# A change to a kernel

A Trainium2 kernel in raw Bass. Each change is traced through the code before it is run; then its result is given, and at the end why.

## The inputs

From the reference program:

~~~python
D_MODEL = 1024
BATCH = 1
SEQ = 512
DEPTH = 1
CHUNK = 64
EPS = 1e-6
FFN_DIM = 2816
GLA_HEADS = 4
GLA_DK = D_MODEL // 2
GLA_DV = D_MODEL
GLA_HK = GLA_DK // GLA_HEADS
GLA_HV = GLA_DV // GLA_HEADS
GLA_GK_RANK = 16
GLA_GATE_NORM = 16.0
SSM_D_INNER = 2 * D_MODEL
SSM_HEADDIM = 64
SSM_HEADS = SSM_D_INNER // SSM_HEADDIM
SSM_GROUPS = 8
SSM_HPG = SSM_HEADS // SSM_GROUPS
SSM_DSTATE = 128
SSM_CONV = 4
SSM_CONV_DIM = SSM_D_INNER + 2 * SSM_GROUPS * SSM_DSTATE
ATT_HEADS = 16
ATT_HD = D_MODEL // ATT_HEADS
ATT_W = ATT_HEADS * ATT_HD
ATT_LEFT_CHUNKS = 8
ATT_MAX_REL = 256
N_BRANCH = 3
IN_SIZES = (GLA_DK, GLA_DK, GLA_DV, GLA_DV, GLA_GK_RANK, SSM_D_INNER, SSM_CONV_DIM, SSM_HEADS, ATT_W, ATT_W, ATT_W, N_BRANCH * D_MODEL)
N_IN = sum(IN_SIZES)
kernel_name = 'hybrid_gla_ssd_chunkattn_macaron'
F32 = jnp.float32
~~~

The reference program's inputs, by name, type and shape:

~~~text
x: float32 [1, 512, 1024]
ffn1_norm: float32 [1, 1024]
ffn1_w_gate: float32 [1, 1024, 2816]
ffn1_w_up: float32 [1, 1024, 2816]
ffn1_w_down: float32 [1, 2816, 1024]
mix_norm: float32 [1, 1024]
w_in: float32 [1, 1024, 15408]
gla_w_gk: float32 [1, 16, 512]
gla_b_gk: float32 [1, 512]
gla_norm: float32 [1, 256]
ssm_conv_w: float32 [1, 4, 4096]
ssm_conv_b: float32 [1, 4096]
ssm_dt_bias: float32 [1, 32]
ssm_A_log: float32 [1, 32]
ssm_D: float32 [1, 32]
ssm_norm: float32 [1, 2048]
attn_rel_bias: float32 [1, 513, 16]
gate_bias: float32 [1, 3072]
w_branch_gla: float32 [1, 1024, 1024]
w_branch_ssm: float32 [1, 2048, 1024]
w_branch_attn: float32 [1, 1024, 1024]
w_out: float32 [1, 1024, 1024]
ffn2_norm: float32 [1, 1024]
ffn2_w_gate: float32 [1, 1024, 2816]
ffn2_w_up: float32 [1, 1024, 2816]
ffn2_w_down: float32 [1, 2816, 1024]
final_norm: float32 [1024]
~~~

## The kernel

This version passes the check below. Parts that the changes do not touch are left out, as marked.

~~~python
from contextlib import ExitStack
import numpy as np
import concourse.bass as bass
from concourse import mybir
F32 = mybir.dt.float32
F32R = mybir.dt.float32r
ALU = mybir.AluOpType
ACT = mybir.ActivationFunctionType
P = 128
T = 512
D = 1024
KT = D // P
FFN = 2816
FT = FFN // P
TT = T // P
CH = 64
NCH = T // CH
# ... lines 18 to 75 left out
ROUND = {
    "scalar": {
        "conv_begun": 4, "conv_tanh": 4, "x_copied": 1, "b_copied": 1, "decay_exp": 1, "z_tanh": 2,
        "ssm_squares": 4, "ssm_scaled_act": 2, "ssm_hi": 2,
# ... lines 80 to 82 left out
    "vector": {
        "conv_const": 1, "group_const": 1, "group_norm": 1, "seg_ready": 1, "xdt_ready": 1, "xte_ready": 1, "cb_masked": 1,
        "m_ready": 1, "conv_done": 4, "ssm_chain": 13, "ssm_y": 4, "ssm_scaled": 2, "ssm_lo": 2,
# ... lines 86 to 90 left out
    "tensor": {
        "xb_turned": 1, "cb_done": 1, "u_done": 2, "intra_done": 1, "inter_done": 1,
        "ssm_turned": 1,
# ... lines 94 to 98 left out
def after(name, r, j=0):
    return PER[name] * (r + 1) + j + 1
def last(name, r):
    return PER[name] * (r + 1) + PER[name] if not isinstance(r, int) or r >= 0 else PER[name]
def build(nc, a, out):
    ctx = ExitStack()
    with ctx:
# ... lines 106 to 170 left out
        NH = sb("NH", [P, KT, T], F32R)
        NL = sb("NL", [P, KT, T], F32R)
# ... lines 173 to 175 left out
        XT = sb("XT", [P, 2, T], F32, w)
        BT = sb("BT", [P, T], F32, w)
        CT = sb("CT", [P, T], F32, w)
# ... lines 179 to 197 left out
        SS = sb("SS", [P, NCH, 256], F32, w)
        ST = sb("ST", [P, 256], F32, w)
        Y = sb("Y", [P, TT, 256], F32, w)
# ... lines 201 to 213 left out
        GS = sb("GS", [P, NCH, 256], F32, w)
        GO = sb("GO", [P, TT, 256], F32, w)
        EL = sb("EL", [P, NCH], F32, w)
# ... lines 217 to 247 left out
        G = ctx.enter_context(nc.psum_tensor("G", [P, 3, T], F32))
        I01 = ctx.enter_context(nc.psum_tensor("I01", [P, 2 * T], F32))
        I2 = ctx.enter_context(nc.psum_tensor("I2", [P, T], F32))
        I34 = ctx.enter_context(nc.psum_tensor("I34", [P, 2 * T], F32))
        kept_rows = nc.dram_tensor("kept_rows", (2, TT * HS, CH), F32, kind="Internal").ap()
        sems = {}
# ... lines 254 to 257 left out
        split_hi, split_lo, slab_done = sem("split_hi"), sem("split_lo"), sem("slab_done")
# ... lines 259 to 340 left out
        def _(pool):
# ... lines 342 to 366 left out
                pool.wait_ge(norm_var, 4 + half_no)
                cols = slice(2 * half_no, 2 * half_no + 2)
                nc.gpsimd.tensor_tensor(rstd4[:, cols], var4[:, cols], minus_half[:, cols], ALU.pow).then_inc(norm_rstd, 1)
            def norm(k):
                pool.wait_ge(norm_var, k + 1)
                nc.gpsimd.tensor_tensor(rstd4[:, 0:TT], var4[:, 0:TT], minus_half[:, 0:TT], ALU.pow).then_inc(norm_rstd, 1)
            def ssm(g):
                pool.wait_ge(sems["ssm_squares"], last("ssm_squares", g))
                pool.wait_ge(sems["ssm_scaled"], last("ssm_scaled", g - 1))
                pool.wait_ge(sems["ssm_scaled_act"], last("ssm_scaled_act", g - 1))
                inc(nc.gpsimd.tensor_tensor(var4[:, 0:TT], ss4[:], four_eps[:], ALU.add), "ssm_var")
                pool.wait_ge(sems["ssm_var"], after("ssm_var", g))
                inc(nc.gpsimd.tensor_tensor(rstd4[:, 0:TT], var4[:, 0:TT], minus_half[:, 0:TT], ALU.pow), "ssm_rstd")
            def gla(hd):
                pool.wait_ge(sems["gla_var"], after("gla_var", hd))
                inc(nc.gpsimd.tensor_tensor(rstd4[:, 0:TT], var4[:, 0:TT], minus_half[:, 0:TT], ALU.pow), "gla_rstd")
            def ffn(f):
                def tile(ft, t):
                    pool.wait_ge(gate_ready, FT * f + ft + 1)
                    nc.gpsimd.tensor_tensor(hid[:, t, :], hid[:, t, :], rms[:], ALU.mult).then_inc(gate_rms, 1)
                tile(0, 0)
                with pool.Fori(0, FT // 3) as i:
                    for t in range(3):
                        tile(3 * i + t + 1, (t + 1) % 3)
            norm(0)
            pool.wait_ge(wgk_landed, 3 * 16)
            nc.gpsimd.tensor_copy(WGK[:], wgk_raw).then_inc(wgk_split, 1)
            pool.wait_ge(wgk_split, 1)
            nc.gpsimd.tensor_tensor(WGK[32:64, :], wgk_raw[32:64, :], WGK[32:64, :].bitcast(F32),
                                    ALU.subtract).then_inc(wgk_split, 1)
            pool.wait_ge(wgk_split, 2)
            ffn(0)
            norm(1)
            with pool.Fori(0, NG - 1) as i:
                ssm(i)
            ssm(NG - 1)
            pool.wait_ge(sems["ssm_lo"], last("ssm_lo", NG - 1))
            nc.gpsimd.memset(RM[:], 1.0).then_inc(gk_pool, 1)
            pool.wait_ge(gk_pool, 1)
            nc.gpsimd.memset(RM[:].rearrange("p (c t) -> p c t", t=CH)[:, :, 0:1], 0.0).then_inc(gk_pool, 1)
            for hd in range(HG - 1):
                gla(hd)
            k_last = At(W_GLA + 6 * (HG - 1) + 3)
            pool.wait_ge(g_free[k_last.slot], k_last.read)
            for s in range(2):
                nc.gpsimd.memset(bias[0:CH, s, T - CH:T], MASKED).then_inc(bias_masked, 1)
            gla(HG - 1)
            norm(2)
            ffn(1)
            norm_last(0)
            norm_last(1)
        @block.tensor
        def _(pe):
            mm = nc.tensor.matmul
            pe.wait_ge(consts, 1)
            for _ in range(WARM):
                mm(I2[:, 0:P], ones[:], ones[:], start=True, stop=True)
            for name, k in ROUND["tensor"].items():
# ... lines 425 to 441 stand in the diff
                if piece == (4 if fresh else 0):
                    need_slab(n)
                which, k0 = piece // 2, piece % 2 * 4
                W, R = ((WH, RH), (WH, RL), (WL, RH))[which]
                for k in range(k0, k0 + 4):
                    ins = mm(dst, slab(W, n)[:, k * P:(k + 1) * P], R[:, k, :], start=piece == 0 and k == 0,
                             stop=piece == 5 and k == KT - 1)
                if piece == 5:
                    ins.then_inc(slab_done, 1)
            def fm_fresh(dst, n, stage, source=(UH, UL, uh_ready, ul_ready), before=None):
                RH, RL, hi_ready, lo_ready = source
                need_slab(n)
                for k in range(KT):
                    if before is not None and k == KT - 2:
                        before()
                    pe.wait_ge(hi_ready, 8 * stage + k + 1)
                    mm(dst, slab(WH, n)[:, k * P:(k + 1) * P], RH[:, k, :], start=k == 0, stop=False)
                    mm(dst, slab(WL, n)[:, k * P:(k + 1) * P], RH[:, k, :], start=False, stop=False)
                    pe.wait_ge(lo_ready, 8 * stage + k + 1)
                    ins = mm(dst, slab(WH, n)[:, k * P:(k + 1) * P], RL[:, k, :], start=False, stop=k == KT - 1)
                ins.then_inc(slab_done, 1)
            def fm_first(dst, n):
                pe.wait_ge(split_hi, n.value + 1)
                for k in range(AHEAD):
                    pe.wait_ge(uh_ready, k + 1)
                    mm(dst, slab(WH, n)[:, k * P:(k + 1) * P], UH[:, k, :], start=k == 0, stop=False)
                for k in range(AHEAD):
                    pe.wait_ge(ul_ready, k + 1)
                    mm(dst, slab(WH, n)[:, k * P:(k + 1) * P], UL[:, k, :], start=False, stop=False)
                need_slab(n)
                for k in range(AHEAD):
                    mm(dst, slab(WL, n)[:, k * P:(k + 1) * P], UH[:, k, :], start=False, stop=False)
                for k in range(AHEAD, KT):
                    pe.wait_ge(uh_ready, k + 1)
                    mm(dst, slab(WH, n)[:, k * P:(k + 1) * P], UH[:, k, :], start=False, stop=False)
                    mm(dst, slab(WL, n)[:, k * P:(k + 1) * P], UH[:, k, :], start=False, stop=False)
                    pe.wait_ge(ul_ready, k + 1)
                    ins = mm(dst, slab(WH, n)[:, k * P:(k + 1) * P], UL[:, k, :], start=False, stop=k == KT - 1)
                ins.then_inc(slab_done, 1)
            def tm_tile(n, wn, j, thirds=range(3), source=(NH, NL)):
                if j == 0 and thirds[0] == 0:
                    need_slab(n)
                    need_slab(n + 1)
                dst = G[:, (wn + j // 2).slot, (j % 2) * 256:(j % 2 + 1) * 256]
                for which in thirds:
                    U, W = ((source[0], WH), (source[1], WH), (source[0], WL))[which]
                    for k in range(KT):
                        ins = mm(dst, U[:, k, j * P:(j + 1) * P],
                                 slab(W, n + k // 4)[:, (k % 4) * 256:(k % 4 + 1) * 256],
                                 start=which == 0 and k == 0, stop=which == 2 and k == KT - 1)
                if j == TT - 1 and which == 2:
                    ins.then_inc(slab_done, 2)
            def bank_free(wn):
                pe.wait_ge(g_free[wn.slot], wn.free)
            def bank_read(wn):
                pe.wait_ge(g_free[wn.slot], wn.read)
            def norm_total(k):
                pe.wait_ge(acc_updated, RES0 + 8 * k + 8)
# ... lines 500 to 526 left out
            def last_half(half_no, steps):
                n0 = N_DOWN2 + 3 * (KT - 1)
                dst = (I01[:, T:T + 256], I34[:, 0:256])[half_no]
                for c, which in steps:
                    n, (k0, k1) = At(n0 + c), DOWN_K[c]
                    need_slab(n)
                    W, R = ((WH, HH), (WH, HL), (WL, HH))[which]
                    for k in range(k0, k1):
                        ins = mm(dst, slab(W, n)[:, (k - k0) * P:(k - k0 + 1) * P], R[:, k, HALVES[half_no]],
                                 start=(c, which) == (0, 0) and k == 0, stop=(c, which) == (2, 2) and k == k1 - 1)
# ... lines 537 to 543 left out
            def ffn(f):
                n0, nd = (N_FFN1, N_DOWN1) if f == 0 else (N_FFN2, N_DOWN2)
                def tile(ft, n):
                    pe.wait_ge(hid_ready, FT * f + ft + 1)
                    fm(G[:, n.slot, :], n, UH, UL)
                    pe.wait_ge(gate_scaled, FT * f + ft + 1)
                    fm(G[:, (n + 1).slot, :], n + 1, UH, UL)
# ... lines 551 to 557 left out
                if f == 0:
# ... lines 559 to 565 left out
                    fm(I01[:, 0:T], n + 3, UH, UL)
                    fm(I01[:, T:], n + 4, UH, UL)
                    fm(I34[:, T:], n + 5, UH, UL)
# ... lines 569 to 581 left out
                def down(m, t, c, n):
# ... lines 583 to 586 left out
                    blocks(I01[:, t * T:(t + 1) * T], n, *DOWN_K[c], HH, HL, c == 0, c == 2).then_inc(slab_done, 1)
# ... lines 588 to 591 left out
                if f:
                    for c in range(3):
                        down(KT - 2, 0, c, At(nd + 3 * (KT - 2) + c))
                    pe.wait_ge(h_updated, 8 * 2 + KT)
                    steps = [(c, which) for c in range(3) for which in range(3)]
                    last_half(0, steps).then_inc(last_done, 1)
                    last_half(1, steps[:2])
                    first_sums()
                    last_half(1, steps[2:4])
                    spread_half(0)
                    last_half(1, steps[4:]).then_inc(last_done, 1)
            def half(c):
                return slice(CH * (c % 2), CH * (c % 2) + CH)
            def dt_turn():
                bank_read(At(0))
                for j in range(TT):
                    ins = nc.tensor.transpose(I01[:, j * 32:(j + 1) * 32], dtv[LR_ROWS:P, j * P:(j + 1) * P],
                                              ident[LR_ROWS:P, LR_ROWS:P])
                ins.then_inc(dt_pe, 1)
            def dt_sums():
                pe.wait_ge(dt_dve, DA_READY)
                da = SC[:, 0:4, :].rearrange("p j h -> p (j h)")
                mm(I34[:, 0:128], upto_t[:], da, start=True, stop=True)
                mm(I34[:, 128:256], after_r[:].bitcast(F32), da, start=True, stop=True)
                for c in range(NCH):
                    o = (T if c % 2 else 256) + 32 * (c // 2)
                    ins = mm(I34[:, o:o + 32], ones[half(c), :], SC[half(c), c // 2, :], start=True, stop=True)
                ins.then_inc(dt_pe, 1)
            def ssm_turn(g):
                pe.wait_ge(sems["conv_done"], last("conv_done", g))
                pe.wait_ge(sems["ssm_lo"], last("ssm_lo", g - 1))
                pe.wait_ge(sems["cb_masked"], last("cb_masked", g - 1))
                for j in range(TT):
                    for f in range(2):
                        nc.tensor.transpose(I01[:, j * 256 + f * P:j * 256 + (f + 1) * P],
                                            XT[:, f, j * P:(j + 1) * P], ident[:])
                for j in range(TT):
                    ins = nc.tensor.transpose(I2[:, j * P:(j + 1) * P], BT[:, j * P:(j + 1) * P], ident[:])
                inc(ins, "xb_turned")
            def rows_turn():
                pe.wait_ge(dt_act, 7)
                nc.tensor.transpose(I34[:, 0:P], SC[:, 24:28, :].rearrange("p j h -> p (j h)"),
                                    ident[:]).then_inc(rows_turned, 1)
            def ssm_cb_u(g):
                pe.wait_ge(sems["b_copied"], after("b_copied", g))
                for c in range(NCH):
                    ins = mm(I2[half(c), (c // 2) * CH:(c // 2 + 1) * CH], BT[:, c * CH:(c + 1) * CH],
                             CT[:, c * CH:(c + 1) * CH], start=True, stop=True)
                inc(ins, "cb_done")
                pe.wait_ge(sems["xte_ready"], after("xte_ready", g))
                pe.wait_ge(sems["xdt_ready"], after("xdt_ready", g))
                pe.wait_ge(sems["x_copied"], after("x_copied", g))
                for c in range(4):
                    ins = mm(update(c), BK[half(c), c // 2, :], XTE[half(c), c // 2, :],
                             start=True, stop=True)
                inc(ins, "u_done")
                pe.wait_ge(rows_copied, 1)
                pe.wait_ge(sems["ssm_y"], after("ssm_y", g - 1, 0))
                for c in range(4, 7):
# ... lines 651 to 656 stand in the diff
                        for s in (half(0), half(1)):
                            ins = mm(I01[s, j * 256 + rr * CH:j * 256 + (rr + 1) * CH], M[s, j, rr, :],
                                     XDT[s, j, rr * CH:(rr + 1) * CH], start=True, stop=True)
                inc(ins, "intra_done")
# ... lines 661 to 668 stand in the diff
            def turn_back(src, dst, ready, g, done):
                for name in ready:
                    pe.wait_ge(sems[name], last(name, g))
                for f in range(2):
                    for j in range(TT):
# ... lines 674 to 685 stand in the diff
                        bank_free(wn + t)
                        bank_free(wn + t + 1)
                        for j in range(TT):
                            tm_tile(n + t, wn + t, j)
                            between.get(u + j, lambda: None)()
                        t, u = t + 2, u + 4
            def output(n, wn, RH, RL):
                bank_free(wn)
                fm(G[:, wn.slot, :], n, RH, RL)
            def output_half(n, wn, half_no):
                if half_no == 0:
                    bank_free(wn)
                need_slab(n)
                blocks(G[:, wn.slot, :], n, half_no * KT, half_no * KT + KT, SH, SL, half_no == 0,
                       half_no == 1).then_inc(slab_done, 1)
            def output_part(n, wn, k0, k1, RH, RL, begin, end, block0=0):
                for which, (W, R) in enumerate(((WH, RH), (WH, RL), (WL, RH))):
                    for k in range(k0, k1):
                        b = block0 + k - k0
                        ins = mm(G[:, wn.slot, :], slab(W, n)[:, b * P:(b + 1) * P], R[:, k, :],
                                 start=begin and which == 0 and k == k0, stop=end and which == 2 and k == k1 - 1)
                if end:
                    ins.then_inc(slab_done, 1)
            pe.wait_ge(consts, N_CONSTS)
            ffn(0)
            fm_fresh(G[:, 0, :], At(N_SMALL), 1, before=lambda: norm_total(1))
            n, wn = At(N_SSM), At(W_SSM)
            bank_free(wn)
            for piece in range(6):
                fm_piece(G[:, wn.slot, :], n, UH, UL, piece)
                if piece == 0:
                    norm_spread(1)
            bank_free(wn + 1)
            fm(G[:, (wn + 1).slot, :], n + 1, UH, UL)
            dt_turn()
            for t in (2, 3):
                bank_free(wn + t)
                fm(G[:, (wn + t).slot, :], n + t, UH, UL)
            bank_free(wn + 4)
            bank_free(wn + 5)
            for j in range(TT):
                tm_tile(n + 4, wn + 4, j, source=(UH, UL))
            dt_sums()
            pe.wait_ge(uh_ready, 24)
# ... lines 730 to 741 stand in the diff
            ssm_turn(g)
# ... lines 743 to 750 stand in the diff
            turn_back(Y, I01, ("ssm_scaled", "ssm_scaled_act"), g, "ssm_turned")
            need_slab(n + 5)
            output_part(n + 5, wn + 3, KT, 2 * KT - 2, SH, SL, False, False)
            pe.wait_ge(sems["ssm_lo"], last("ssm_lo", NG - 1))
            pe.wait_ge(lr_ready, 1)
            pe.wait_ge(wgk_split, 2)
            for hd in range(HG):
                dst = (I01[:, 0:T], I01[:, T:], I34[:, 0:T], I34[:, T:])[hd]
                ins = mm(dst, WGK[:, hd * P:(hd + 1) * P], LR[:], start=True, stop=True)
            ins.then_inc(gk_pe, 1)
            output_part(n + 4, wn + 1, 2 * KT - 2, 2 * KT, SH, SL, False, True, KT - 2)
            output_part(n + 5, wn + 3, 2 * KT - 2, 2 * KT, SH, SL, False, True, KT - 2)
            with pe.Fori(0, 2) as i:
                for t in range(3):
                    n, wn = At(N_MERGE1 + 6 + 3 * t, i, 9), At(W_MERGE1 + 4 + 2 * t, i, 6)
                    output(n, wn, NH, NL)
                    output_half(n + 1, wn + 1, 0)
                    output_half(n + 2, wn + 1, 1)
            def gla_a(hd):
                pe.wait_ge(sems["gla_qh"], after("gla_qh", hd))
                bank_read(At(W_GLA + 6 * hd + 3))
                for c in range(NCH):
                    ins = mm(I2[half(c), (c // 2) * CH:(c // 2 + 1) * CH], KH[:, c * CH:(c + 1) * CH],
                             QH[:, c * CH:(c + 1) * CH], start=True, stop=True)
                inc(ins, "gla_a_done")
                pe.wait_ge(sems["gla_lo"], last("gla_lo", hd - 1))
                for j in range(TT):
                    ins = nc.tensor.transpose(I34[:, j * P:(j + 1) * P], KT_[:, j * P:(j + 1) * P], ident[:])
                inc(ins, "gla_kt_turned")
            def gla_u(hd):
                pe.wait_ge(sems["gla_kt_copied"], after("gla_kt_copied", hd))
                for s in range(2):
                    bank_read(At(W_GLA + 6 * hd + 1 + s))
                pe.wait_ge(sems["gla_o_ready"], last("gla_o_ready", hd - 1))
                for c in range(4):
                    ins = mm(update(c), KK[half(c), c // 2, :], GV[half(c), c // 2, :],
                             start=True, stop=True)
                inc(ins, "gla_u_done")
                for c in range(4, 7):
                    ins = mm(update(c), KK[half(c), c // 2, :], GV[half(c), c // 2, :],
                             start=True, stop=True)
                inc(ins, "gla_u_done")
            def gla_o(hd):
                pe.wait_ge(sems["gla_a_masked"], after("gla_a_masked", hd))
                pe.wait_ge(sems["gla_chain"], last("gla_chain", hd))
                pe.wait_ge(sems["gla_qt"], after("gla_qt", hd))
                for c in range(NCH):
                    j, s = c // 2, half(c)
                    mm(I01[s, j * 256:(j + 1) * 256], QT[:, c * CH:(c + 1) * CH], GS[:, c, :], start=j % 2 == 0,
                       stop=False, skip_group_check=True)
                for c in range(NCH):
                    j, s = c // 2, half(c)
                    ins = mm(I01[s, j * 256:(j + 1) * 256], GA[s, j, :], GV[s, j, :], start=False, stop=True,
                             skip_group_check=True)
                inc(ins, "gla_o_done")
            GLA_KINDS = ("fm", "tm", "fm", "tm")
            project(At(N_GLA), At(W_GLA), GLA_KINDS, {})
            pe.wait_ge(gk_dve, GK_EVICTED)
            for hd in range(HG - 1):
                project(At(N_GLA + 6 * (hd + 1)), At(W_GLA + 6 * (hd + 1)), GLA_KINDS, {
                    0: lambda: gla_a(hd), 1: lambda: gla_u(hd), 4: lambda: gla_o(hd),
                    8: lambda: turn_back(GO, I34, ("gla_o_ready",), hd, "gla_turned")})
            def att_s(q, f):
# ... lines 814 to 819 left out
                for e, i, which in SCORE_ORDER:
                    if (e, i, which) == (0, 1, 0):
                        pe.wait_ge(sems["att_s_mid"], after("att_s_mid", q, f))
                    Q, K = ((AQH, AKH), (AQL, AKH), (AQH, AKL))[which]
                    h2 = half(e)
                    ins = mm(head_psum(e, P_OFF[i], (i + 1) * P), Q[h2, f, i * P:(i + 1) * P], K[h2, f, 0:(i + 1) * P],
                             start=which == 0, stop=which == 2)
                    if (e, i, which) == (1, 1, 2):
                        inc(ins, "att_s_mid")
                inc(ins, "att_s")
            def turn_blocks(e, blocks):
                for b in blocks:
# ... lines 832 to 856 left out
            def att_pieces(q, begin, end):
                for k in range(begin, end):
                    if q == NQ:
                        merge2_piece(k)
                    elif k < 24:
# ... lines 862 to 864 left out
                        fm_piece(G[:, wn.slot, :], n, NH, NL, k % 6)
# ... lines 866 to 873 left out
            for begin, end, then in (
                    (0, 6, lambda: gla_a(hd)), (6, 10, lambda: gla_u(hd)), (10, 18, lambda: gla_o(hd)),
                    (18, 28, lambda: turn_back(GO, I34, ("gla_o_ready",), hd, "gla_turned"))):
                att_pieces(0, begin, end)
                then()
            att_pieces(0, 28, PIECES)
            BRANCH = ((NH, NL), (GH, GL), (NH, NL), (AH, AL))
# ... lines 881 to 908 left out
            for m in range(1, KT):
                pe.wait_ge(h_updated, 8 + m + 1)
                fm(I01[:, (m % 2) * T:(m % 2 + 1) * T], At(N_OUT + m), MH, ML)
# ... lines 912 to 917 left out
        def _(act):
# ... lines 919 to 926 left out
            def hi(n):
# ... lines 928 to 930 left out
                if n.k >= RING:
                    act.wait_ge(slab_done, n.value - RING + 1)
# ... lines 933 to 1033 left out
            def conv_begin(p, t, n, wn, weights=True):
# ... lines 1035 to 1037 left out
                else:
                    act.wait_ge(slab_done, n.value + 1)
# ... lines 1040 to 1051 left out
            def raw_z(n, wn):
                act.wait_ge(slab_done, n.value + 2)
# ... lines 1054 to 1061 left out
            def z_tanh(p, n, wn):
                act.wait_ge(slab_done, n.value + 2)
# ... lines 1064 to 1067 left out
            def ssm_copy_exp(g, n=None):
# ... lines 1069 to 1076 left out
                act.wait_ge(sems["u_done"], last("u_done", g - 1))
                inc(nc.scalar.copy(BK[:].rearrange("p j c -> p (j c)"), I2[:]), "b_copied")
                if n is not None:
                    hi(n)
            def squares(src, dump, dst, name, g, scale=1.0):
                for j in range(TT):
                    act.wait_ge(sems[name], after(name, g, j - 1))
                    inc(A(dump[:], src(j), ACT.Square, scale=scale, accum_out=dst[:, j:j + 1]), name)
            def ssm_squares(g):
                act.wait_ge(sems["ssm_y"], last("ssm_y", g))
                act.wait_ge(sems["ssm_chain"], last("ssm_chain", g))
                squares(lambda j: Y[:, j, :], ssm_dump, ss4, "ssm_squares", g, 1.0 / 16)
            def ssm_scale(g):
                act.wait_ge(sems["ssm_rstd"], last("ssm_rstd", g))
                for j in range(TT // 2):
                    inc(A(Y[:, j, :], Y[:, j, :], ACT.Copy, scale=rstd4[:, j:j + 1]), "ssm_scaled_act")
            def evict_hi(src, dstH, k0, scale, turned, g, name):
                act.wait_ge(sems[turned], last(turned, g))
                for f in range(2):
                    inc(A(dstH[:, bass.ds(k0 + f, 1), :].rearrange("p a t -> p (a t)"), src[:, f * T:(f + 1) * T],
# ... lines 1097 to 1099 left out
            def gate_tanh(wn, slot, n, col):
                act.wait_ge(slab_done, n.value + 1)
# ... lines 1102 to 1118 left out
            for m in range(KT):
# ... lines 1120 to 1122 left out
                nc.scalar.copy(NH[:, m, :], un[:, m, :]).then_inc(uh_ready, 1)
# ... lines 1124 to 1127 left out
            def ssm_first():
# ... lines 1129 to 1146 left out
                for s in range(2):
                    act.wait_ge(z_scaled, 2 * s + 2)
                    inc(A(Y[:, 2 * s:2 * s + 2, :], ZS[:, 2 * s:2 * s + 2, :], ACT.Tanh, scale=0.5), "z_tanh")
# ... lines 1150 to 1152 left out
            def ssm_round(p, n, wn, inner, not_last=True):
                first = isinstance(p, int) and p == 1
                for t in range(4):
# ... lines 1156 to 1159 left out
                    if t == 0 and not first:
                        ssm_copy_exp(inner, n + 3)
# ... lines 1162 to 1165 left out
                    if t == 3:
                        ssm_squares(inner)
                    conv_tanh(p, t, wn + t)
                ssm_scale(inner)
# ... lines 1170 to 1173 left out
                evict_hi(I01, SH, 2 * inner, ssm_norm_cols, "ssm_turned", inner, "ssm_hi")
# ... lines 1175 to 1191 left out
            evict_hi(I01, SH, 2 * g, ssm_norm_cols, "ssm_turned", g, "ssm_hi")
# ... lines 1193 to 1218 left out
            def gla_proj(p, n, wn, inner):
                act.wait_ge(slab_done, n.value + 1)
# ... lines 1221 to 1223 left out
                if inner is not None:
                    act.wait_ge(sems["gla_kt_turned"], after("gla_kt_turned", inner))
                    inc(nc.scalar.copy(KK[:].rearrange("p j c -> p (j c)"), I34[:, 0:T]), "gla_kt_copied")
                gla_exps(p)
                act.wait_ge(slab_done, n.value + 3)
# ... lines 1229 to 1234 left out
                if inner is not None:
                    gla_squares(inner)
                act.wait_ge(slab_done, n.value + 4)
                hi(n + 6)
                act.wait_ge(slab_done, n.value + 6)
# ... lines 1240 to 1243 left out
                if inner is not None:
                    evict_hi(I34, GH, 2 * inner, gla_norm_cols, "gla_turned", inner, "gla_hi")
# ... lines 1246 to 1258 left out
            def att_out(q, t, n, wn):
                act.wait_ge(slab_done, n.value + t + 1)
# ... lines 1261 to 1264 left out
            def att_v(q, n, wn):
                act.wait_ge(slab_done, n.value + 6)
# ... lines 1267 to 1356 left out
        def _(dve):
# ... lines 1358 to 1410 left out
            def residual(m, k, n, bank, scale):
                dve.wait_ge(slab_done, n.value + 1)
                V.scalar_tensor_tensor(tile_of(h, m), I01[:, bank * T:(bank + 1) * T], scale, tile_of(h, m),
                                       ALU.mult, ALU.add).then_inc(h_updated, 1)
            def ffn(f):
                n0, nd = (N_FFN1, N_DOWN1) if f == 0 else (N_FFN2, N_DOWN2)
                def tile(ft, n, t):
# ... lines 1418 to 1429 left out
                    dve.wait_ge(slab_done, n.value + 1)
# ... lines 1431 to 1434 left out
                    dve.wait_ge(slab_done, n.value + 2)
# ... lines 1436 to 1514 left out
            def raw_evict(t, n, wn):
                dve.wait_ge(slab_done, n.value + 1)
                V.tensor_tensor(raw_x(t), G[:, wn.slot, :], rms[:], ALU.mult).then_inc(g_free[wn.slot], 1)
            def norm_mixer():
# ... lines 1519 to 1521 left out
                def scaled_lo(m):
                    dve.wait_ge(uh_ready, 16 + m + 1)
                    V.tensor_tensor(NL[:, m, :], un[:, m, :], NH[:, m, :].bitcast(F32),
# ... lines 1525 to 1591 left out
            def conv_silu(p, t):
# ... lines 1593 to 1598 left out
                dst = (XT[:, 0, :], XT[:, 1, :], BT[:], CT[:])[t]
                inc(V.scalar_tensor_tensor(dst, TH[:, t % 2, :], 1.0, CV[:, t % 2, :], ALU.add, ALU.mult), "conv_done")
# ... lines 1601 to 1621 left out
            def ssm_m(g):
                dve.wait_ge(sems["cb_masked"], after("cb_masked", g))
                dve.wait_ge(sems["decay_exp"], after("decay_exp", g))
                inc(V.tensor_tensor(M[:], M[:], CBM[:].unsqueeze(2).to_broadcast([P, TT, HPG, CH]), ALU.mult),
                    "m_ready")
            def ssm_chain(g):
# ... lines 1628 to 1630 left out
                for c in range(7):
                    u = update(c)
                    dve.wait_ge(sems["u_done"], after("u_done", g, 0 if c < 4 else 1))
                    if c == 0:
                        inc(V.tensor_copy(SS[:, 1, :], u), "ssm_chain")
                        k += 1
                    else:
                        dve.wait_ge(sems["ssm_chain"], after("ssm_chain", g, k - 1))
                        inc(V.tensor_tensor(heads(ST[:]), heads(SS[:, c, :]), bc(gsc[:, 16 + c, :], CH), ALU.mult),
                            "ssm_chain")
                        k += 1
                        dve.wait_ge(sems["ssm_chain"], after("ssm_chain", g, k - 1))
                        inc(V.tensor_tensor(SS[:, c + 1, :], ST[:], u, ALU.add), "ssm_chain")
                        k += 1
                assert k == PER["ssm_chain"]
            def ssm_y(g):
                dve.wait_ge(sems["inter_done"], after("inter_done", g))
                dve.wait_ge(sems["ssm_turned"], last("ssm_turned", g - 1))
                yf = Y[:].rearrange("p j c -> p (j c)")
# ... lines 1650 to 1658 left out
            def ssm_scale(g):
                dve.wait_ge(sems["ssm_rstd"], last("ssm_rstd", g))
                for j in range(TT // 2, TT):
                    inc(V.tensor_scalar(Y[:, j, :], Y[:, j, :], rstd4[:, j:j + 1], None, ALU.mult), "ssm_scaled")
            def evict_lo(src, dH, dL, k0, scale, hi_name, g, name):
                for f in range(2):
                    dve.wait_ge(sems[hi_name], after(hi_name, g, f))
                    inc(V.scalar_tensor_tensor(tile_of(dL, k0 + f), src[:, f * T:(f + 1) * T], scale[f],
                                               tile_of(dH, k0 + f).bitcast(F32), ALU.mult, ALU.subtract), name)
            def take_output(wn, gate_wn, n, slot, nt):
                dve.wait_ge(g_free[gate_wn.slot], gate_wn.read)
                dve.wait_ge(slab_done, n.value + 1)
                dst = gate_th[:, slot, :] if nt is None else tile_of(merged, nt)
                V.scalar_tensor_tensor(dst, gate_th[:, slot, :], 1.0, G[:, wn.slot, :],
# ... lines 1673 to 1681 left out
                if kind == 3:
                    dve.wait_ge(mh_ready, nt + 1)
                    V.scalar_tensor_tensor(tile_of(ML, nt), tile_of(merged, nt), 0.5, tile_of(MH, nt).bitcast(F32),
                                           ALU.mult, ALU.subtract).then_inc(ml_ready, 1)
                lo(n + 3)
            def merge2_head(k):
                nt, kind = MERGE2_HEAD[k]
                gate = MERGE2_HEAD.index((nt, kind - kind % 2))
                merge2_part(nt, kind, At(N_MERGE2 + k), At(W_MERGE2 + k), At(W_MERGE2 + gate))
            dve.wait_ge(cst_landed, 16)
            V.tensor_scalar(half_gate_bias[:], cst[:, C_GATE:C_GATE + 3 * KT], 0.5, None,
                            ALU.mult).then_inc(half_bias, 1)
            for m in range(AHEAD):
                raw_lo(m, 0)
            lo(At(0))
            for m in range(AHEAD, KT):
                raw_lo(m, 0)
            lo(At(1))
            dve.wait_ge(squared, 2)
            V.tensor_tensor(acc[:], sq[:, 0, :], sq[:, 1, :], ALU.add).then_inc(acc_updated, 2)
            for m in range(2, KT):
                accumulate(m, 0, m % 4)
                if m == 3:
                    lo(At(2))
            ffn(0)
            norm_mixer()
            def ssm_first():
                n, wn = At(N_SSM), At(W_SSM)
                conv_silu(0, 1)
                conv_taps(0, 2, n + 2, wn + 2)
                conv_taps(0, 3, n + 3, wn + 3)
                conv_silu(0, 2)
                conv_silu(0, 3)
                conv_consts(1)
                group_norm(0)
                lo(n + 7)
                dt_to_end()
                group_scalars(0)
                conv_taps(1, 0, n + 6, wn + 6)
                ssm_x(0)
                lo(n + 8)
            def first_z():
                for s in range(2):
                    z = ZS[:, 2 * s:2 * s + 2, :]
                    dve.wait_ge(sems["z_tanh"], after("z_tanh", 0, s))
                    V.scalar_tensor_tensor(z, Y[:, 2 * s:2 * s + 2, :], 1.0, z, ALU.add, ALU.mult).then_inc(z_gated, 1)
                dve.wait_ge(z_gated, 2)
            def ssm_round(p, n, wn, inner):
                first = isinstance(p, int)
                if not first:
                    conv_consts(p)
                    group_norm(inner)
                for t in range(4):
                    if t or not first:
                        conv_taps(p, t, n + t, wn + t)
                    if t == 0 and not first:
                        ssm_x(inner)
# ... lines 1739 to 1746 stand in the diff
                    if t == 1 and first:
                        first_z()
                    if t == 2:
                        ssm_y(inner)
                decay_logs(p)
                ssm_scale(inner)
                z_silu(p, wn + 4)
                lo(n + 7)
                evict_lo(I01, SH, SL, 2 * inner, ssm_norm_cols, "ssm_hi", inner, "ssm_lo")
                group_scalars(p)
                lo(n + 8)
            ssm_norm_cols = [ggrp[:, f:f + 1] for f in range(2)]
            gla_norm_cols = [cst[:, C_GN + f:C_GN + f + 1] for f in range(2)]
            ssm_first()
            ssm_round(1, At(N_SSM + 6), At(W_SSM + 6), 0)
            with dve.Fori(0, NG - 2) as i:
                taps_n[0] = 0
                taps_base[0] = 8 * i + 16
                ssm_round(i + 2, At(N_SSM + 12, i, 6), At(W_SSM + 12, i, 6), i + 1)
            g = NG - 1
            n, wn = At(N_MERGE1), At(W_MERGE1)
            group_norm(g)
            lo(n + 3)
            ssm_x(g)
            ssm_cb(g)
            ssm_chain(g)
            ssm_m(g)
            lo(n + 4)
            ssm_y(g)
            lo(n + 5)
            ssm_scale(g)
            evict_lo(I01, SH, SL, 2 * g, ssm_norm_cols, "ssm_hi", g, "ssm_lo")
            lo(n + 6)
            take_output(wn + 1, wn, n + 4, 0, 0)
            lo(n + 7)
            take_output(wn + 3, wn + 2, n + 5, 1, 1)
            lo(n + 8)
            dve.wait_ge(gk_pe, 1)
            for hd in range(HG):
                src = (I01[:, 0:T], I01[:, T:], I34[:, 0:T], I34[:, T:])[hd]
                V.tensor_scalar(BB[:, hd, :], src, cst[:, C_GB + hd:C_GB + hd + 1], None, ALU.add).then_inc(gk_dve, 1)
                dve.wait_ge(gk_dve, 2 * hd + 1)
                V.scalar_tensor_tensor(EX[:, hd, :], BB[:, hd, :], -1.0, BB[:, hd, :], ALU.mult,
                                       ALU.max).then_inc(gk_dve, 1)
            for i in range(2):
                for t in range(3):
                    n, wn = At(N_MERGE1 + 6 + 3 * t + 9 * i), At(W_MERGE1 + 4 + 2 * t + 6 * i)
                    lo(n + 3)
                    lo(n + 4)
                    take_output(wn + 1, wn, n + 2, (2 + t) % 3, 3 * i + t + 2)
                    lo(n + 5)
            k = 2 * HG
            assert k == GK_EVICTED
            dve.wait_ge(gk_pool, 2)
            for hd in range(HG):
                dve.wait_ge(gk_act, 2 * hd + 2)
                V.scalar_tensor_tensor(TB[:, hd % 2, :], BB[:, hd, :], 0.0, EX[:, hd, :], ALU.min,
                                       ALU.subtract).then_inc(gk_dve, 1)
                k += 1
                dve.wait_ge(gk_dve, k)
                V.tensor_tensor_scan(BB[:, hd, :], RM[:], TB[:, hd % 2, :], 0.0, ALU.mult, ALU.add).then_inc(gk_dve, 1)
                k += 1
                dve.wait_ge(gk_dve, k)
            V.memset(GS[:, 0, :], 0.0).then_inc(gk_dve, 1)
            def chunks(ap):
                return ap.rearrange("p (c t) -> p c t", t=CH)
            def gla_proj(p, n, wn, inner):
                dve.wait_ge(sems["gla_exp"], last("gla_exp", p - 1))
                b3 = chunks(BB[:, p, :])
                inc(V.tensor_tensor(chunks(TB[:, 0, :]), b3, bc(b3[:, :, CH // 2], CH), ALU.subtract), "gla_t")
                inc(V.tensor_tensor(chunks(TB[:, 1, :]), bc(b3[:, :, CH - 1], CH), b3, ALU.subtract), "gla_t")
                lo(n + 3)
                if inner is not None:
                    gla_a_chain(inner)
                dve.wait_ge(sems["gla_exp"], after("gla_exp", p))
                dve.wait_ge(g_free[wn.slot], wn.read)
                dve.wait_ge(sems["gla_a_done"], last("gla_a_done", p - 1))
                inc(V.scalar_tensor_tensor(QH[:], QR[:], GLA_SCALE, EX[:, 0, :], ALU.mult, ALU.mult), "gla_qh")
                dve.wait_ge(sems["gla_o_done"], last("gla_o_done", p - 1))
                inc(V.scalar_tensor_tensor(QT[:], QR[:], GLA_SCALE, EX[:, 2, :], ALU.mult, ALU.mult), "gla_qt")
                lo(n + 4)
                lo(n + 5)
                if inner is not None:
                    gla_out(inner)
                dve.wait_ge(slab_done, n.value + 4)
                dve.wait_ge(sems["gla_kt_turned"], last("gla_kt_turned", p - 1))
                inc(V.tensor_tensor(KH[:], G[:, (wn + 3).slot, :], EX[:, 1, :], ALU.mult), "gla_kh")
# ... lines 1834 to 1843 left out
                if inner is not None:
                    evict_lo(I34, GH, GL, 2 * inner, gla_norm_cols, "gla_hi", inner, "gla_lo")
# ... lines 1846 to 1898 left out
            def att_qk_lo(q, t):
                n, wn = At(N_ATT + 6 * q + t), At(W_ATT + 6 * q + t)
                kind, f = t % 2, t // 2
                dve.wait_ge(slab_done, n.value + 1)
# ... lines 1903 to 1965 left out
def score_order():
    starts = []
    for e, tiles in enumerate(((3, 2, 1, 0), (1, 3, 2, 0))):
        at = 0
        for i in tiles:
            for which in range(3):
                starts.append((at, e, i, which))
                at += (i + 1) * P
    return tuple((e, i, which) for at, e, i, which in sorted(starts, key=lambda s: s[:2]))
# ... lines 1975 to 1983 left out
def down_slabs(w):
    t = fm_slabs(w)
    out = np.zeros((t.shape[0], 3, P, SLAB), np.float32)
    for c, (k0, k1) in enumerate(DOWN_K):
        out[:, c, :, 0:(k1 - k0) * P] = t[:, :, k0 * P:k1 * P]
# ... lines 1989 to 2062 left out
~~~

## The check

Each version is built for the chip and then run in the instruction-level simulator with its race detector on. The run must end, and the outputs must be finite and agree with the reference within bounds. A version can fail by a data race, a semaphore race, a deadlock, NaN or inf, wrong values, a read of memory that it has not written, or a refusal by the build. The simulator fills memory that was never written with NaN and refuses most reads of bytes that still belong to an earlier tile. The race detector takes semaphore waits and drains, with what follows from them, as order. Queue order serves between TensorE's matmuls and transposes, except in the row-tile case below; on another engine it does not order a compute instruction's write after an earlier compute instruction's read, whatever the distance. It also counts as data races, when nothing orders them, two engines on one PSUM bank and 32-partition quadrant, reads included; two matmuls from different row tiles of one tiling mode into one bank and quadrant; and two Pool instructions in which different Q7 cores both read or both write the same 16 partitions, the cores being counted from each operand's start partition. A wait on an engine's compute instruction covers its earlier compute instructions. Most reads of SBUF or PSUM bytes last written under another tensor's name are refused, padding included.

## Change 1, to the kernel above

~~~diff
--- before.py
+++ after.py
@@ -425,17 +425,19 @@
                 pe.sem_inc(sems[name], k)
             def need_slab(n):
                 pe.wait_ge(split_lo, n.value + 1)
-            def blocks(dst, n, k0, k1, RH, RL, begin, end):
+            def blocks(dst, n, k0, k1, RH, RL, begin, end, before_last=None):
                 ins = None
                 for which, (W, R) in enumerate(((WH, RH), (WH, RL), (WL, RH))):
                     for k in range(k0, k1):
+                        if before_last is not None and which == 2 and k == k1 - 1:
+                            before_last()
                         ins = mm(dst, slab(W, n)[:, (k - k0) * P:(k - k0 + 1) * P], R[:, k, :],
                                       start=begin and which == 0 and k == k0,
                                       stop=end and which == 2 and k == k1 - 1)
                 return ins
-            def fm(dst, n, RH, RL):
+            def fm(dst, n, RH, RL, before_last=None):
                 need_slab(n)
-                blocks(dst, n, 0, KT, RH, RL, True, True).then_inc(slab_done, 1)
+                blocks(dst, n, 0, KT, RH, RL, True, True, before_last).then_inc(slab_done, 1)
             def fm_piece(dst, n, RH, RL, piece, fresh=False):
                 if fresh and piece == 0:
                     pe.wait_ge(split_hi, n.value + 1)
@@ -651,6 +653,8 @@
                     ins = mm(update(c), BK[half(c), c // 2, :], XTE[half(c), c // 2, :],
                              start=True, stop=True)
                 inc(ins, "u_done")
+            def intra_inputs(g):
+                pe.wait_ge(sems["m_ready"], after("m_ready", g))
             def ssm_intra(g):
                 for j in range(TT):
                     for rr in range(HPG):
@@ -661,8 +665,6 @@
             def ssm_inter(g):
                 pe.wait_ge(sems["ssm_chain"], last("ssm_chain", g))
                 for c in range(NCH):
-                    if c == NCH - 2:
-                        pe.wait_ge(sems["m_ready"], after("m_ready", g))
                     ins = mm(I34[half(c), (c // 2) * 256:(c // 2 + 1) * 256], CT[:, c * CH:(c + 1) * CH],
                              SS[:, c, :], start=True, stop=True)
                 inc(ins, "inter_done")
@@ -674,12 +676,12 @@
                         ins = nc.tensor.transpose(dst[:, f * T + j * P:f * T + (j + 1) * P],
                                                   src[:, j, f * P:(f + 1) * P], ident[:])
                 inc(ins, done)
-            def project(n, wn, kinds, between):
+            def project(n, wn, kinds, between, before_last={}):
                 t = u = 0
                 for kind in kinds:
                     if kind == "fm":
                         bank_free(wn + t)
-                        fm(G[:, (wn + t).slot, :], n + t, NH, NL)
+                        fm(G[:, (wn + t).slot, :], n + t, NH, NL, before_last.get(u))
                         between.get(u, lambda: None)()
                         t, u = t + 1, u + 1
                     else:
@@ -730,12 +732,14 @@
             pe.wait_ge(ul_ready, 24)
             SSM_KINDS = ("fm", "fm", "fm", "fm", "tm")
             project(At(N_SSM + 6), At(W_SSM + 6), SSM_KINDS, {
-                0: lambda: (ssm_turn(0), rows_turn()), 1: lambda: ssm_cb_u(0), 3: lambda: (ssm_inter(0), ssm_intra(0)),
-                7: lambda: turn_back(Y, I01, ("ssm_scaled", "ssm_scaled_act"), 0, "ssm_turned")})
+                0: lambda: (ssm_turn(0), rows_turn()), 1: lambda: ssm_cb_u(0), 3: lambda: (ssm_intra(0), ssm_inter(0)),
+                7: lambda: turn_back(Y, I01, ("ssm_scaled", "ssm_scaled_act"), 0, "ssm_turned")},
+                {3: lambda: intra_inputs(0)})
             with pe.Fori(1, NG - 1) as i:
                 project(At(N_SSM + 6, i, 6), At(W_SSM + 6, i, 6), SSM_KINDS, {
-                    0: lambda: ssm_turn(i), 1: lambda: ssm_cb_u(i), 3: lambda: (ssm_inter(i), ssm_intra(i)),
-                    7: lambda: turn_back(Y, I01, ("ssm_scaled", "ssm_scaled_act"), i, "ssm_turned")})
+                    0: lambda: ssm_turn(i), 1: lambda: ssm_cb_u(i), 3: lambda: (ssm_intra(i), ssm_inter(i)),
+                    7: lambda: turn_back(Y, I01, ("ssm_scaled", "ssm_scaled_act"), i, "ssm_turned")},
+                {3: lambda: intra_inputs(i)})
             g = NG - 1
             n, wn = At(N_MERGE1), At(W_MERGE1)
             output(n, wn, NH, NL)
@@ -743,8 +747,9 @@
             output_half(n + 1, wn + 1, 0)
             ssm_cb_u(g)
             output(n + 2, wn + 2, NH, NL)
+            intra_inputs(g)
+            ssm_intra(g)
             ssm_inter(g)
-            ssm_intra(g)
             output_half(n + 3, wn + 3, 0)
             need_slab(n + 4)
             output_part(n + 4, wn + 1, KT, 2 * KT - 2, SH, SL, False, False)
@@ -1739,8 +1744,8 @@
                     lo(n + t + 3)
                     if t == 1:
                         ssm_cb(inner)
+                        ssm_m(inner)
                         ssm_chain(inner)
-                        ssm_m(inner)
                     conv_silu(p, t)
                     if t == 0 and first:
                         decay_logs(0)
~~~

### Trace

1. The diff, hunk by hunk.
- `blocks`, `fm`: an optional `before_last` is called before the matmul `which == 2`, `k == k1 - 1`, which carries `slab_done`.
- `intra_inputs(g)`: new, one TensorE wait on `m_ready`.
- `ssm_inter`: the `m_ready` wait at `c == NCH - 2` is removed; it writes `I34`, reads `CT`, `SS`.
- `project`: passes `before_last.get(u)` to `fm`.
- The two SSM `project` calls: at `u = 3`, `ssm_intra` (writes `I01`, reads `M`, `XDT`) now precedes `ssm_inter`; the `m_ready` wait goes inside the fourth `fm`.
- Last group: `intra_inputs(g)`, `ssm_intra(g)`, `ssm_inter(g)`.
- VectorE `ssm_round`, `t == 1`: `ssm_m` now precedes `ssm_chain`. The VectorE tail for `g = NG - 1` keeps chain, then `ssm_m`.

2. Placement and counts. With kinds `fm, fm, fm, fm, tm`, `u` runs 0 to 3 over the `fm` slabs and 4 to 7 over the `tm` tiles, so key 3 is the fourth `fm`. The hook fires once, at `which == 2`, `k == 7`, the last of 24 matmuls. `PER["m_ready"]` is 1, so `after("m_ready", g)` is `g + 2`: 2 for group 0, 5 for `i = 3`, 8 for `i = 6`, 9 for group 7. Before its first group the queue runs `pe.sem_inc(sems[name], k)` for its own names; VectorE's counterpart is left out, and the wait value is unchanged from the old one. Each group waits once. Other callers of `blocks` pass no hook. A wait inside an accumulation group changes no `start` or `stop` flag; `fm_fresh` has such waits between matmuls on one `dst`.

3. Can the earlier wait deadlock? `slab_done` for slab `n + 3` now depends on `m_ready`. VectorE order in the round: `conv_taps(p, 0)`, `ssm_x`, `lo(n + 3)`, `conv_silu(p, 0)`, `conv_taps(p, 1)`, `lo(n + 4)`, `ssm_cb`, `ssm_m`. `ssm_m` waits `cb_masked` and `decay_exp`. `cb_done` is raised in `ssm_cb_u` at `u = 1`, ahead of the hook. `lo(n + 4)` needs `hi(n + 4)`, which waits `slab_done` at `n.value - RING + 1`; `RING` is left out, but `hi(n + 3)` in `ssm_copy_exp` at `t == 0` and the steady lookahead of three slabs mean `hi(n + 4)` at `t == 1` needs only slabs up to about `n + 1`. The ScalarE line that raises `decay_exp` is left out. The printed lines bound it: `ssm_m` already stood at `t == 1`, ahead of `lo(n + 5)` at `t == 2`, and ScalarE first needs `slab_done` for `n + 3` in the `conv_begin` of tile 3. No printed line puts `decay_exp` behind that.

4. The swap on VectorE. `ssm_m` writes `M`, reads `CBM`; its wait on `cb_masked` orders it after `ssm_cb` on the same engine. `ssm_chain` reads `update(c)`, `gsc`, writes `SS`, `ST`, with its own waits on `u_done` and `ssm_chain`. The two share no buffer. Did `ssm_m` inherit order from `ssm_chain`'s waits? It would need earlier readers of `M` finished: `ssm_intra(g - 1)`. `ssm_cb(g)` precedes it, and `cb_done(g)` is raised by a later TensorE matmul than `ssm_intra(g - 1)`; `decay_exp` covers ScalarE's write of `M`. The wait on `cb_done` itself lies in the omitted body of `ssm_cb`.

5. What `ssm_intra` loses. Before, it stood behind `pe.wait_ge(sems["ssm_chain"], last("ssm_chain", g))` and `m_ready`; now only behind `m_ready`, which in the rounds no longer covers the chain. Its inputs: `M` by `m_ready`, `XDT` by `xdt_ready` in `ssm_cb_u`. Its output `I01`: readers of the transposed x are covered by `xte_ready`, `xdt_ready`, `x_copied`, all waited in `ssm_cb_u` earlier on the queue. The remaining question is whether `update(c)` lies in `I01`, where the chain still reads. Its definition is left out. The printed waits point elsewhere: `gla_u` writes `update(c)` behind `gla_kt_copied`, the copy out of `I34[:, 0:T]`; the second part of `ssm_cb_u` waits `rows_copied`, and `rows_turn` wrote `I34[:, 0:P]`; `gla_turned` and `gla_lo` also use `I34`. Seven updates of 256 fp32 columns on 128 partitions need 1792 columns, however, and `I34` has 1024.

6. Resolving that count. `update(0..3)` fill 4 × 256 = 1024 columns. `update(4..6)` follow with no wait on the chain between (in `gla_u` the second loop follows `inc(ins, "gla_u_done")` directly), so they cannot reuse those columns; 768 further columns are needed. PSUM: `G` 3 banks, `I01` 2, `I2` 1, `I34` 2, all 8. `G` rotates for projections. `I2` has 512 columns and holds the CB product until `ssm_cb` reads it, with no `cb_masked(g)` wait in `ssm_cb_u`. So the seven updates occupy both `I01` and `I34`: 1792 of 2048 columns. Step 5's reading "elsewhere" is therefore incomplete.

7. The waits agree with that split. The first four updates wait `xte_ready`, `xdt_ready`, `x_copied`, which free `I01` of the transposed x (`x_copied` feeds no operand of these matmuls). The last three wait `rows_copied` and `ssm_y(g - 1)`, which free `I34`. Either way round, at least 768 columns of `I01` hold updates that `ssm_chain` reads.

8. Group 0 followed through. `ssm_intra(0)` writes `I01[s, j * 256 + rr * CH : ...]` for `j` 0 to 3, `rr` 0 to 3 (heads of 64 in 256), both halves `s`: all 1024 columns, both banks, all quadrants. It is ordered after `ssm_m(0)` by `m_ready` ≥ 2. VectorE runs `ssm_chain(0)` after `ssm_m(0)`: `V.tensor_copy(SS[:, 1, :], u)` and six `V.tensor_tensor(SS[:, c + 1, :], ST[:], u, ALU.add)`. TensorE waits `ssm_chain` ≥ 26 only in `ssm_inter`, after `ssm_intra`. The chain waits `u_done` only, never `intra_done`. Nothing orders the writes against the reads, in either direction. The Trainium skill, PSUM — Partial Sum Buffer, states that two engines on one bank and quadrant collide even at different addresses, so a disjoint column range would not help. The same holds for `i` = 1 to 6.

9. Last group: VectorE runs `ssm_chain(7)` before `ssm_m(7)`, so `m_ready` ≥ 9 covers the chain and `ssm_intra(7)` is ordered.

10. `ssm_y` waits `inter_done`; `ssm_inter` now follows `ssm_intra`, and the Trainium skill, TensorE: Matmul & The Clock Gate, states matmuls end in program order, so that wait covers both. `ssm_inter` lost the `m_ready` wait, which now precedes all eight of its matmuls. Intra and inter write different banks; the update matmuls and intra keep their queue order.

11. Weighing. No deadlock follows from the printed lines, though `decay_exp` and `RING` are unseen. The fault that follows is step 8: `ssm_intra` overwrites `I01` while `ssm_chain` may still read updates there, lacking order on every schedule from group 0. It rests on the bank count of step 6, since `update` is not printed. Wrong values would come later than the detector's report. The forecast is a data race on `I01`.

Verdict before the run: it fails with a data race (chance of passing: 14 in 100).

### Result

The version failed with a data race.

~~~text
PsumBankConflict: PSUM bank conflict (core 0): PE WRITE(I01) and the earlier DVE READ(I01) both use PSUM bank 3, partitions 0-31, and nothing orders them: the earlier instruction is DVE instruction #266 and engine PE is only synchronized with DVE instructions through #265.
Prior Instruction I-8733 : DVE TensorCopy wait:S[u_done]>=3 out=[dt.float32@SS_set+256:[[2048, 128], [1, 256]]] in=[dt.float32@I01_set:[[1024, 128], [1, 256]]]  update:S[ssm_chain]++1
Current Instruction I-1289 :  PE Matmult out=[dt.float32@I01_set:[[1024, 64], [1, 64]]] in=[dt.float32@XDT_set:[[1024, 64], [1, 64]], dt.float32@M_set:[[1024, 64], [1, 64]]] start_tensor_calc=True stop_tensor_calc=True tile_size=(64, 64) tile_position=(0, 0) 
~~~

## Trying a fix

Step 8 found this fault. `DVE READ(I01)` is `ssm_chain(0)`'s first copy (`u_done` ≥ 3), #266; the `PE WRITE(I01)` is `ssm_intra(0)`, synchronized through #265 by `m_ready`. `intra_inputs` must also wait for the whole chain, since `update` is left out; this keeps both new orders.

~~~diff
--- before.py
+++ after.py
@@ -655,4 +655,5 @@
                 inc(ins, "u_done")
             def intra_inputs(g):
+                pe.wait_ge(sems["ssm_chain"], last("ssm_chain", g))
                 pe.wait_ge(sems["m_ready"], after("m_ready", g))
             def ssm_intra(g):
~~~

`last("ssm_chain", 0)` is 26, past all 13 increments of group 0, so every chain read of `I01` precedes `ssm_intra`. The chain waits only for itself and `u_done` in its printed lines, and `u_done` is raised at `u = 1`, before the hook at `u = 3`, so no cycle appears in them. `ssm_inter` repeats a satisfied wait. The remaining risk is a left-out reader that relied on `intra_done` covering `ssm_inter`; the printed `ssm_y` waits `inter_done`, which makes that unlikely. Chance of passing: 87 in 100.

The patched version passed the check.

The run confirms that a wait for the chain closes the conflict and brings no deadlock; not run on a chip. The patch cures the fault but likely adds more order than needed: `ssm_intra` waits for the adds of `update(4)` to `update(6)` too, giving up that overlap. The hook also stands before the matmul that raises `slab_done` for slab `n + 3`, so in the rounds that slab's readers now wait for the chain as well. For group 7 `m_ready` already covered the chain. "The chain waits only for itself and `u_done`" is partly a guess: three of its lines are left out.

## Why change 1 failed

Two engines that use one PSUM bank and 32-partition quadrant need an order between them, whatever the columns. The rule comes from the message and from the Trainium skill, PSUM — Partial Sum Buffer. Before the change, `ssm_intra` followed `ssm_inter` on TensorE's queue and so stood behind its wait for `last("ssm_chain", g)`. In the rounds VectorE also ran `ssm_m` after `ssm_chain`, so `m_ready` covered the chain too. The change took away both orders.

On a chip the fault could do harm, depending on timing (not run): overlap gives `PSUM_COLLISION` and wrong reads by that page, and a matmul that runs ahead of the read overwrites an unread update.

The trace in hindsight. Step 8 decided it, by the right cause, using step 6's count. Step 5's "The printed waits point elsewhere" is false for `update(0)`, which the message shows in `I01`, columns 0 to 255; step 6 called that reading incomplete. Step 8's "The chain waits `u_done` only" is inexact: the chain also waits on `ssm_chain`, and three of its lines are not printed. The wait values 2, 5, 8, 9 and 26 recount correctly. Steps 6 and 7 inferred `update` without its definition; the message confirms `I01` for `c = 0` and says nothing of the other updates. Step 3 guessed at `RING` and the place of `decay_exp`, and step 4 rested on the omitted `ssm_cb`. The patched version keeps the hook and the swap in `ssm_round` and ends clean in the simulator, which settles both doubts there.

To carry over. When TensorE blocks are reordered, or a VectorE increment is moved ahead of other work, list the waits each matmul used to inherit and check that every access by another engine to its PSUM bank and quadrant is still ordered against it. Where a helper hides a PSUM address, counting columns against the eight banks can show which tensor it shares.
